# A change to a kernel

A Trainium2 kernel in raw Bass for eight cores. Each change is traced through the code before it is run; then its result is given, and at the end why.

## The inputs

From the reference program:

~~~python
D_MODEL = 1024
BATCH = 16
SEQ = 4096
DEPTH = 2
DEC_BATCH = 8
DEC_SEQ = 64
PAST_LEN = 4096
D_MIX = D_MODEL
POOL_WIDTH = D_MIX // 2
POOL_GROUPS = 4
POOL_GROUP_DIM = POOL_WIDTH // POOL_GROUPS
POOL_WINDOWS = (2, 4, 8, 16)
POOL_KEEP = max(POOL_WINDOWS) - 1
SGU_WIDTH = D_MIX - POOL_WIDTH
SGU_HEADS = 4
SGU_HEAD_DIM = SGU_WIDTH // SGU_HEADS
SGU_CHUNK = 128
D_IN = POOL_WIDTH + 2 * SGU_WIDTH
D_FF = 4 * D_MODEL
N_MOD = 6
EPS = 1e-6
def setup_inputs(seed: int = 0) -> dict:
    key = jax.random.key(seed)
    ks = jax.random.split(key, 20)
    f32 = jnp.float32
    nrm = lambda k, shape: jax.random.normal(k, shape, f32)
    return {
        "x_prompt": nrm(ks[0], (BATCH, SEQ, D_MODEL)),
        "x_sample": nrm(ks[1], (DEC_BATCH, DEC_SEQ, D_MODEL)),
        "state_pool": nrm(ks[2], (DEPTH, DEC_BATCH, POOL_KEEP, POOL_WIDTH)),
        "c_prompt": nrm(ks[3], (BATCH, D_MODEL)),
        "c_sample": nrm(ks[4], (DEC_BATCH, D_MODEL)),
        "w_ada": nrm(ks[5], (DEPTH, D_MODEL, N_MOD * D_MODEL)) * (0.5 * D_MODEL ** -0.5),
        "b_ada": nrm(ks[6], (DEPTH, N_MOD * D_MODEL)) * 0.02,
        "norm_mix_g": 1.0 + 0.05 * nrm(ks[7], (DEPTH, D_MODEL)),
        "w_in": nrm(ks[8], (DEPTH, D_MODEL, D_IN)) * D_MODEL ** -0.5,
        "w_pool": nrm(ks[9], (DEPTH, POOL_GROUPS, POOL_GROUP_DIM, POOL_GROUP_DIM)) * POOL_GROUP_DIM ** -0.5,
        "pool_scale": 1.0 + 0.1 * nrm(ks[10], (DEPTH, POOL_WIDTH)),
        "v_norm_g": 1.0 + 0.05 * nrm(ks[11], (DEPTH, SGU_WIDTH)),
        "v_norm_b": 0.02 * nrm(ks[12], (DEPTH, SGU_WIDTH)),
        "w_spatial": nrm(ks[13], (DEPTH, SGU_HEADS, SGU_CHUNK, SGU_CHUNK)) * SGU_CHUNK ** -0.5,
        "b_spatial": 1.0 + 0.1 * nrm(ks[14], (DEPTH, SGU_HEADS, SGU_CHUNK)),
        "w_out": nrm(ks[15], (DEPTH, D_MIX, D_MODEL)) * D_MIX ** -0.5,
        "norm_ffn_g": 1.0 + 0.05 * nrm(ks[16], (DEPTH, D_MODEL)),
        "w_ff1": nrm(ks[17], (DEPTH, D_MODEL, D_FF)) * D_MODEL ** -0.5,
        "w_ff2": nrm(ks[18], (DEPTH, D_FF, D_MODEL)) * D_FF ** -0.5,
        "final_norm_g": 1.0 + 0.05 * nrm(ks[19], (D_MODEL,)),
    }
~~~

## The kernel

This version passes the check below. Parts that the changes do not touch are left out, as marked.

~~~python
import numpy as np
from contextlib import ExitStack
import concourse.bass as bass
import concourse.mybir as mybir
from concourse.bass_utils import run_bass_kernel_spmd
F32 = mybir.dt.float32
BF16 = mybir.dt.bfloat16
AF = mybir.ActivationFunctionType
ALU = mybir.AluOpType
NCORES = 8
D = 1024
KD = 8
DEPTH = 2
SEQ = 4096
DEC = 64
NTOK = 2 * SEQ + DEC
TILE = 1024
TILEW = TILE + 64
SUB = 512
EPS = 1e-6
RING = 5
NTI = 8
NTL = NTI * DEPTH
NBANK = 8
NNF = 3
NRF = 2
POOL_W = (2, 4, 8, 16)
C_C = 0
C_BADA = 24
C_GMIX = 120
C_GFFN = 136
C_GFIN = 152
C_PSC = 160
C_GV = 168
C_BV = 176
C_INV = 184
NSMALL = 248
class Sub:
    def __init__(self, ti, s):
# ... lines 40 to 43 left out
        else:
# ... lines 45 to 48 left out
            self.g0 = self.b * SEQ + t0
        self.cn = min(128, self.n)
        self.nch = self.n // self.cn
def subs_of(ti):
    return [Sub(ti, s) for s in range(3 if ti == NTI - 1 else 2)]
# ... lines 54 to 71 left out
NORM_NO = {key: n for n, key in enumerate(norm_order())}
NORM_AT = list(norm_order())
H_NO = {key: n for n, key in enumerate(k for k in NORM_AT if k[2])}
def fin_no(i, s):
    if i // DEPTH == NTI - 1 and s:
        return 2 * (i // DEPTH) + 3 - s
    return 2 * (i // DEPTH) + s
def build_nc():
    nc = bass.Bass("TRN2", target_bir_lowering=False)
    dt_in = lambda n, s: nc.dram_tensor(n, s, F32, kind="ExternalInput").ap()
    dt_out = lambda n, s: nc.dram_tensor(n, s, F32, kind="ExternalOutput").ap()
    x_fm = dt_in("x_fm", [128, KD, NTOK])
    smallp_d = dt_in("smallp", [128, NSMALL])
    bsrow_d = dt_in("bsrow", [DEPTH, 512])
    gbrow_d = dt_in("gbrow", [DEPTH, 1024])
    maskt_d = dt_in("maskt", [128, 128])
    wspT_d = dt_in("wspT", [128, DEPTH * 4 * 128])
    wpool_d = dt_in("wpool_l", [128, DEPTH * 4 * 128])
    statein_d = dt_in("statein", [128, DEPTH * 4 * 16])
    w_ada = dt_in("w_ada", [DEPTH, D, 6 * D])
    w_in = dt_in("w_in", [DEPTH, D, 1536])
    w_out = dt_in("w_out", [DEPTH, D, D])
    w_ff1 = dt_in("w_ff1", [DEPTH, D, 4 * D])
    w_ff2 = dt_in("w_ff2", [DEPTH, 4 * D, D])
    y_fm = dt_out("y_fm", [128, KD, NTOK])
    pool_out = dt_out("pool_out", [128, 3 * DEPTH * 4 * 16])
    vout = dt_out("vout", [DEPTH, DEC, 512])
    wo_fold = nc.dram_tensor("wo_fold", [DEPTH, 2, 128, 4096], BF16).ap()
    with ExitStack() as es:
        sb = lambda n, s, d: es.enter_context(nc.sbuf_tensor(n, s, d))
        sem = lambda n: es.enter_context(nc.semaphore(n))
        xs = [sb("xs%d" % j, [128, KD, SUB], F32) for j in range(3)] + [sb("xs3", [128, KD, DEC], F32)]
        h = sb("h", [128, KD, TILEW], BF16)
        Z = sb("Z", [128, 16 * TILEW], BF16)
        hid = Z[:, :].rearrange("p (f t) -> p f t", f=16)
        yab = Z[:, 0:8 * TILEW].rearrange("p (k t) -> p k t", k=8)
        u_t = Z[:, 8 * TILEW:12 * TILEW].rearrange("p (k t) -> p k t", k=4)
        n_t = Z[:, 12 * TILEW:12 * TILEW + 2048].rearrange("p (c n) -> p c n", c=4)
        sf = [sb("sf%d" % j, [128, SUB], F32) for j in range(4)]
        sums = [[sb("sums%d%d" % (j, q), [128, SUB], BF16) for q in range(2)] for j in range(2)]
        rs = [sb("rs%d" % j, [128, SUB], F32) for j in range(2)]
        nf = [sb("nf%d" % j, [128, SUB], F32) for j in range(NNF)]
        rf = [sb("rf%d" % j, [128, SUB], F32) for j in range(NRF)]
        sgu = sb("sgu", [128, SUB], F32)
        vg = [sb("vg%d" % j, [128, 512], F32) for j in range(4)]
        a_sub = sb("a_sub", [128, 4, 32 + SUB], F32)
        pa = sb("pa", [128, 16 + SUB], F32)
        pb = sb("pb", [128, 16 + SUB], F32)
        fix16 = sb("fix16", [128, 16], F32)
        st6 = sb("st6", [128, 4, 6], F32)
        mv = sb("mv", [128, 4, 2], F32)
        sd = sb("sd", [128, 4], F32)
        ring = [sb("ring%d" % j, [128, 4096], BF16) for j in range(RING)]
        smallp = sb("smallp_sb", [128, NSMALL], F32)
        scb = sb("scb", [128, KD, 3], BF16)
        mod = sb("mod", [128, DEPTH, 48, 3], F32)
        gm1 = sb("gm1", [128, DEPTH, KD, 3], F32)
        gm2 = sb("gm2", [128, DEPTH, KD, 3], F32)
        WT = sb("WT", [128, DEPTH * 4, 128], BF16)
        maskb = sb("maskb", [128, 128], BF16)
        Bt = sb("Bt", [128, DEPTH * 4, 128], F32)
        wpool = sb("wpool", [128, DEPTH * 4, 128], BF16)
        wpraw = xs[2][:, 2:4, :]
        statein = sb("statein_sb", [128, DEPTH, 4, 16], F32)
        halo = sb("halo", [128, DEPTH, 4, 16], F32)
        halo_s = sb("halo_s", [128, DEPTH, 4, 16], F32)
        ones = sb("ones", [128, 128], BF16)
        ps = [es.enter_context(nc.psum_tensor("ps%d" % i, [128, 512], F32)) for i in range(8)]
        WTraw = Z[:, 0:1024].rearrange("p (a t) -> p a t", t=128)
        bsr = [xs[2][:, l, :] for l in range(DEPTH)]
        bank_full = [sem("bank_full%d" % b) for b in range(NBANK)]
        bank_free = [sem("bank_free%d" % b) for b in range(NBANK)]
        ring_full = [sem("ring_full%d" % j) for j in range(RING)]
        x_in = [[sem("x_in%d%d" % (j, k)) for k in range(KD)] for j in range(4)]
        y_out = [[sem("y_out%d%d" % (j, k)) for k in range(KD)] for j in range(4)]
        small_in, state_in, bs_in = sem("small_in"), sem("state_in"), sem("bs_in")
        wsp_in, wpool_in = sem("wsp_in"), sem("wpool_in")
        wpool_done, fold_stored = sem("wpool_done"), sem("fold_stored")
        ones_done, wt_done, bt_done, scb_done = sem("ones_done"), sem("wt_done"), sem("bt_done"), sem("scb_done")
        gm_done = sem("gm_done")
        sq_done, sum_step = sem("sq_done"), sem("sum_step")
        rs_inv, nf_done, h_done, fin_done = sem("rs_inv"), sem("nf_done"), sem("h_done"), sem("fin_done")
        halo_in, halo_out = sem("halo_in"), sem("halo_out")
        pad_done, pool_step, d_done, fix_step = sem("pad_done"), sem("pool_step"), sem("d_done"), sem("fix_step")
        st_done, mv_done = sem("st_done"), sem("mv_done")
        sd_ln, sd_inv = sem("sd_ln"), sem("sd_inv")
        n_done, yb_done, hid_done = sem("n_done"), sem("yb_done"), sem("hid_done")
        gb_loaded, gb_step, gb_done = sem("gb_loaded"), sem("gb_step"), sem("gb_done")
        pool_stored = [[sem("pool_stored%d%d" % (b, l)) for l in range(DEPTH)] for b in range(3)]
        v_stored = sem("v_stored")
        G = {}
        F1_NO = {}
        FREES = []
        FOLD_AT = {}
        def bank(key):
            G[key] = len(G)
            return G[key] % NBANK, G[key] // NBANK
        def full(key):
            return bank_full[G[key] % NBANK], G[key] // NBANK + 1
        def evicted(key):
            return bank_free[G[key] % NBANK], G[key] // NBANK + 1
        def col(c):
            return smallp[:, c:c + 1]
        def sub_no(i, s):
            return 2 * i + s + (1 if i == NTL - 1 else 0)
        def chunks_before(i, s):
            n = 4 * (2 * i + min(s, 2))
            return n + (1 if i == NTL - 1 else 0)
        def tensor_program(e):
            count = {"block": 0, "f1": 0}
            def block_ready(kk):
                i = count["block"]
                count["block"] += 1
                e.wait_ge(ring_full[i % RING], 16 * (i // RING + 1))
                return ring[i % RING][:, :].rearrange("p (k n) -> p k n", k=kk)
            def block_freed(key, at=None):
                if at is None:
                    FREES.append(key)
                else:
                    FREES.insert(at, key)
            def bank_ready(key):
                b, nb = bank(key)
                if nb:
                    e.wait_ge(bank_free[b], nb)
                return b
            def spatial_bias(l):
                b = bank_ready(("bt", l))
                for hh in range(4):
                    ins = e.matmul(ps[b][:, hh * 128:(hh + 1) * 128], ones[:, :], WT[:, l * 4 + hh, :], start=True, stop=True)
                ins.then_inc(bank_full[b], 1)
            def ada_block(l, j):
                blk = block_ready(8)
                b = bank_ready(("ada", l, j))
                for m in range(4):
                    for k in range(KD):
                        ins = e.matmul(ps[b][:, m * 3:m * 3 + 3], blk[:, k, m * 128:(m + 1) * 128], scb[:, k, :],
                                       start=k == 0, stop=k == KD - 1)
                ins.then_inc(bank_full[b], 1)
                block_freed(("ada", l, j))
            def stats(i, sub, which):
                n, no = sub.n, NORM_NO[(i, sub.s, which)]
                b = bank_ready(("st", i, sub.s, which))
                for q in range(2):
                    e.wait_ge(sum_step, 3 * (2 * no + q + 1))
                    ins = e.matmul(ps[b][:, :n], ones[:, :], sums[no % 2][q][:, :n], start=q == 0, stop=q == 1)
                ins.then_inc(bank_full[b], 1)
            def pool_in(i, sub, blk):
                for g in range(4):
                    b = bank_ready(("a", i, sub.s, g))
                    for k in range(KD):
                        ins = e.matmul(ps[b][:, :sub.n], blk[:, k, g * 128:(g + 1) * 128], h[:, k, sub.c0:sub.c0 + sub.n],
                                       start=k == 0, stop=k == KD - 1)
                    ins.then_inc(bank_full[b], 1)
            def gate_u(i, sub, blk):
                for m in range(4):
                    b = bank_ready(("u", i, sub.s, m))
                    for k in range(KD):
                        ins = e.matmul(ps[b][:, :sub.n], blk[:, k, m * 128:(m + 1) * 128], h[:, k, sub.c0:sub.c0 + sub.n],
                                       start=k == 0, stop=k == KD - 1)
                    ins.then_inc(bank_full[b], 1)
            def gate_v(i, sub, blk, c):
                t = sub.c0 + c * sub.cn
                b = bank_ready(("v", i, sub.s, c))
                for k in range(KD):
                    if c == 0:
                        e.wait_ge(h_done, 8 * H_NO[(i, sub.s, 1)] + k + 1)
                    ins = e.matmul(ps[b][0:sub.cn, :], h[:, k, t:t + sub.cn], blk[:, k, :], start=k == 0, stop=k == KD - 1)
                ins.then_inc(bank_full[b], 1)
            def spatial(i, sub):
                l, cn = i % DEPTH, sub.cn
                e.wait_ge(n_done, chunks_before(i, sub.s) + sub.nch)
                for hh in range(4):
                    b = bank_ready(("sp", i, sub.s, hh))
                    for c in range(sub.nch):
                        ins = e.matmul(ps[b][:, c * cn:(c + 1) * cn], n_t[0:cn, c, hh * 128:(hh + 1) * 128],
                                       WT[0:cn, l * 4 + hh, 0:cn], start=True, stop=True)
                    ins.then_inc(bank_full[b], 1)
            def fold(l, half, blk):
                for g in range(4):
                    b = bank_ready(("wo", l, half, g))
                    e.matmul(ps[b][:, :], wpool[:, l * 4 + g, :], blk[:, g, :], start=True, stop=True).then_inc(bank_full[b], 1)
            def out_proj(i, sub, m, blk):
                if m == 0:
                    e.wait_ge(d_done, 4 * (sub_no(i, sub.s) + 1))
                    e.wait_ge(yb_done, 4 * (sub_no(i, sub.s) + 1))
                if i < DEPTH and m % 4 == 0:
                    for g in range(4):
# ... lines 259 to 265 left out
            def ff_up(i, half, sub, fc, blk):
                b = bank_ready(("f1", i, half, sub.s, fc))
                F1_NO[(i, half, sub.s, fc)] = count["f1"]
                count["f1"] += 1
                c = fc % 4 * 128
                for k in range(KD):
                    if half == 0 and fc == 0:
                        e.wait_ge(h_done, 8 * H_NO[(i, sub.s, 2)] + k + 1)
                    ins = e.matmul(ps[b][:, :sub.n], blk[:, k, c:c + 128], h[:, k, sub.c0:sub.c0 + sub.n],
                                   start=k == 0, stop=k == KD - 1)
                ins.then_inc(bank_full[b], 1)
            def ff_down(i, half, sub, m, blk):
                if m == 0:
                    e.wait_ge(hid_done, F1_NO[(i, half, sub.s, 15)] + 1)
                b = bank_ready(("f2", i, half, sub.s, m))
                c = m % 2 * 128
                for fc in range(16):
                    ins = e.matmul(ps[b][:, :sub.n], blk[:, fc, c:c + 128], hid[:, fc, sub.c0:sub.c0 + sub.n],
                                   start=fc == 0, stop=fc == 15)
                ins.then_inc(bank_full[b], 1)
# ... lines 286 to 291 left out
            for i in range(NTL):
                ti, l = divmod(i, DEPTH)
                subs = subs_of(ti)
                A, B, C = subs[0], subs[1], (subs[2] if len(subs) > 2 else None)
# ... lines 296 to 320 left out
                if C:
                    gate_v(i, C, bV, 0)
                    pool_in(i, C, bA)
                    gate_u(i, C, bU)
                block_freed(("v", i, subs[-1].s, subs[-1].nch - 1), 4 if i == 0 else None)
                block_freed(("a", i, subs[-1].s, 3), 6 if i == 0 else None)
                block_freed(("u", i, subs[-1].s, 3))
# ... lines 328 to 424 left out
        def scalar_program(e):
            count = {"nf": 0, "rf": 0, "sq": 0}
            def table(name):
                e.preload_act_table_set(name)
            def square(i, sub, which, k):
                n, no = sub.n, count["sq"]
                count["sq"] += 1
                if k % 4 == 0 and no:
                    e.wait_ge(sum_step, 3 * (no // 4))
                if which == 2:
                    e.wait_ge(*evicted(("o", i, sub.s, k)))
                elif which == 1 and i % DEPTH == 0:
                    e.wait_ge(x_in[sub.xj][k], 16 if sub.sample else 16 * (sub.q // 3 + 1))
                else:
                    e.wait_ge(*evicted(("f2", i - which, 1, sub.s, k)))
                e.activation(out=sf[k % 4][:, :n], in_=xs[sub.xj][:, k, :n], func=AF.Square).then_inc(sq_done, 1)
            def root(i, sub, which):
                no, n = NORM_NO[(i, sub.s, which)], sub.n
                if no >= 2:
                    j, s, w = NORM_AT[no - 2]
                    if w:
                        e.wait_ge(nf_done, 8 * (H_NO[(j, s, w)] + 1))
                    else:
                        e.wait_ge(fin_done, 8 * (fin_no(j, s) + 1))
                key = ("st", i, sub.s, which)
                b, r = G[key] % NBANK, rs[no % 2]
                e.wait_ge(*full(key))
                e.activation(out=r[:, :n], in_=ps[b][:, :n], func=AF.Ln, bias=EPS, scale=1.0 / D).then_inc(bank_free[b], 1)
                e.wait_ge(*evicted(key))
                e.activation(out=r[:, :n], in_=r[:, :n], func=AF.Exp, scale=-0.5).then_inc(rs_inv, 1)
            def affine(i, sub, which, k):
                l, n, no = i % DEPTH, sub.n, count["nf"]
                gm, j0 = (gm1, 0) if which == 1 else (gm2, 24)
                count["nf"] += 1
                if k == 0:
                    if i < DEPTH:
                        e.wait_ge(gm_done, 2 * l + which)
                        e.wait_ge(*evicted(("ada", l, j0 // 4 + 1)))
                        e.wait_ge(*evicted(("ada", l, j0 // 4)))
                    if which == 2:
                        e.wait_ge(*full(("u", i, sub.s, 3)))
                    elif i > 0 and not (sub.sample and i == NTL - 2):
                        e.wait_ge(*full(("f1", i - 1, 1, sub.s, 15)))
                e.wait_ge(nf_done, no + 1)
                e.activation(out=h[:, k, sub.c0:sub.c0 + n], in_=nf[no % NNF][:, :n], func=AF.Identity,
                             bias=mod[:, l, j0 + k, sub.b:sub.b + 1], scale=gm[:, l, k, sub.b:sub.b + 1]).then_inc(h_done, 1)
            def pool_in(i, sub, g):
                b = G[("a", i, sub.s, g)] % NBANK
                if g == 0:
                    e.wait_ge(halo_in, sub_no(i, sub.s) + 1)
                e.wait_ge(*full(("a", i, sub.s, g)))
                e.activation(out=a_sub[:, g, 32:32 + sub.n], in_=ps[b][:, :sub.n], func=AF.Identity).then_inc(bank_free[b], 1)
            def gate_u(i, sub):
                for m in range(4):
                    b = G[("u", i, sub.s, m)] % NBANK
                    e.wait_ge(*full(("u", i, sub.s, m)))
                    e.activation(out=u_t[:, m, sub.c0:sub.c0 + sub.n], in_=ps[b][:, :sub.n], func=AF.Gelu).then_inc(bank_free[b], 1)
            def gate_v(i, sub, c):
                if c == 0:
                    if sub_no(i, sub.s):
                        e.wait_ge(n_done, chunks_before(i, sub.s))
                    if i == NTL - 1 and sub.s == 0:
                        e.wait_ge(v_stored, 16)
                b = G[("v", i, sub.s, c)] % NBANK
                e.wait_ge(*full(("v", i, sub.s, c)))
                e.activation(out=vg[c][0:sub.cn, :], in_=ps[b][0:sub.cn, :], func=AF.Gelu).then_inc(bank_free[b], 1)
            def gate_root(i, sub):
                no = sub_no(i, sub.s)
                e.wait_ge(mv_done, chunks_before(i, sub.s) + sub.nch)
                e.activation(out=sd[0:sub.cn, 0:sub.nch], in_=mv[0:sub.cn, 0:sub.nch, 1], func=AF.Ln, bias=EPS).then_inc(sd_ln, 1)
                e.wait_ge(sd_ln, no + 1)
                e.activation(out=sd[0:sub.cn, 0:sub.nch], in_=sd[0:sub.cn, 0:sub.nch], func=AF.Exp, scale=-0.5).then_inc(sd_inv, 1)
            def fold(l, half):
                j = FOLD_AT[(l, half)] % RING
                for g in range(4):
                    key = ("wo", l, half, g)
                    b = G[key] % NBANK
                    e.wait_ge(*full(key))
                    e.activation(out=ring[j][:, g * 512:(g + 1) * 512], in_=ps[b][:, :], func=AF.Identity).then_inc(bank_free[b], 1)
            def ff_relu(i, half, sub, fc):
                no = count["rf"]
                count["rf"] += 1
                b = G[("f1", i, half, sub.s, fc)] % NBANK
                if no >= NRF:
                    e.wait_ge(hid_done, no - NRF + 1)
                e.wait_ge(*full(("f1", i, half, sub.s, fc)))
                e.activation(out=rf[no % NRF][:, :sub.n], in_=ps[b][:, :sub.n], func=AF.Relu).then_inc(bank_free[b], 1)
            table("silu_and_others")
            e.wait_ge(small_in, 16)
            e.activation(out=scb[:, :, :], in_=smallp[:, C_C:C_C + 24].rearrange("p (k b) -> p k b", b=3),
                         func=AF.Silu).then_inc(scb_done, 1)
            table("natural_log_exp_and_others")
            first = Sub(0, 0)
            for k in range(KD):
                square(0, first, 1, k)
            root(0, first, 1)
            for k in range(KD):
                affine(0, first, 1, k)
            for k in range(KD):
                square(0, Sub(0, 1), 1, k)
            for i in range(NTL):
                ti, l = divmod(i, DEPTH)
                subs = subs_of(ti)
                A, B, C = subs[0], subs[1], (subs[2] if len(subs) > 2 else None)
                late = l == 0 and ti > 0
                if late:
                    table("gelu_and_others")
                    for k in range(4):
                        square(i, B, 1, k)
                    gate_v(i, A, 0)
                    gate_v(i, A, 1)
                    for k in range(4, 8):
                        square(i, B, 1, k)
                    gate_v(i, A, 2)
                    gate_v(i, A, 3)
                    table("natural_log_exp_and_others")
                    root(i, B, 1)
                    affine(i, B, 1, 0)
                    affine(i, B, 1, 1)
                    gate_root(i, A)
                    for g in range(4):
                        pool_in(i, A, g)
                        if g < 3:
                            affine(i, B, 1, 2 + 2 * g)
                            affine(i, B, 1, 3 + 2 * g)
                else:
                    root(i, B, 1)
                    table("gelu_and_others")
                    gate_v(i, A, 0)
                    gate_v(i, A, 1)
                    affine(i, B, 1, 0)
                    affine(i, B, 1, 1)
                    gate_v(i, A, 2)
                    affine(i, B, 1, 2)
                    affine(i, B, 1, 3)
                    gate_v(i, A, 3)
                    affine(i, B, 1, 4)
                    table("natural_log_exp_and_others")
                    affine(i, B, 1, 5)
                    pool_in(i, A, 0)
                    affine(i, B, 1, 6)
                    pool_in(i, A, 1)
                    affine(i, B, 1, 7)
                    gate_root(i, A)
                    pool_in(i, A, 2)
                    pool_in(i, A, 3)
                table("gelu_and_others")
                gate_u(i, A)
                if C:
                    for k in range(KD):
                        square(i, C, 1, k)
                for c in range(4):
                    gate_v(i, B, c)
                table("natural_log_exp_and_others")
                if C:
                    root(i, C, 1)
                pool_in(i, B, 0)
                pool_in(i, B, 1)
                gate_root(i, B)
                pool_in(i, B, 2)
                pool_in(i, B, 3)
                if C:
                    for k in range(KD):
                        affine(i, C, 1, k)
                table("gelu_and_others")
                gate_u(i, B)
                if C:
                    gate_v(i, C, 0)
                    for g in range(4):
                        pool_in(i, C, g)
                    gate_u(i, C)
                table("natural_log_exp_and_others")
                if C:
                    gate_root(i, C)
                if i < DEPTH:
                    fold(l, 0)
                    fold(l, 1)
                for k in range(KD):
                    square(i, A, 2, k)
                root(i, A, 2)
                for k in range(KD):
                    affine(i, A, 2, k)
                for k in range(KD):
                    square(i, B, 2, k)
                for fc in range(12):
                    ff_relu(i, 0, A, fc)
                    if fc == 3:
                        root(i, B, 2)
                    if fc == 4:
                        affine(i, B, 2, 0)
                    if 4 <= fc < 11:
                        affine(i, B, 2, fc - 3)
                if C:
                    for k in range(KD):
                        square(i, C, 2, k)
                for fc in range(12):
                    ff_relu(i, 0, B, fc)
                    if C and fc == 1:
                        root(i, C, 2)
                    if C and 2 <= fc < 10:
                        affine(i, C, 2, fc - 2)
                if C:
                    for fc in range(12):
                        ff_relu(i, 0, C, fc)
                for sub in subs:
                    for fc in range(12, 16):
                        ff_relu(i, 0, sub, fc)
                if late:
                    last = Sub(ti - 1, 1)
                    for k in range(KD):
                        square(i - 1, last, 0, k)
                    root(i - 1, last, 0)
                ahead = l == 1 and ti + 1 < NTI
                nxt = Sub(ti + 1, 0) if ahead else None
                for fb in range(4):
                    for sub in subs:
# ... lines 641 to 669 left out
        def vector_program(e):
            count = {"nf": 0, "fix": 0}
            def modulation(l, j):
                key = ("ada", l, j)
                b = G[key] % NBANK
                e.wait_ge(*full(key))
                c = C_BADA + l * 48 + j * 4
                e.tensor_tensor(out=mod[:, l, j * 4:j * 4 + 4, :], in0=ps[b][:, 0:12].rearrange("p (j b) -> p j b", b=3),
                                in1=smallp[:, c:c + 4].unsqueeze(2).to_broadcast([128, 4, 3]), op=ALU.add).then_inc(bank_free[b], 1)
            def norm_scale(l, which):
                gm, j0, c = (gm1, 8, C_GMIX + l * 8) if which == 1 else (gm2, 32, C_GFFN + l * 8)
                e.wait_ge(*evicted(("ada", l, j0 // 4)))
                e.wait_ge(*evicted(("ada", l, j0 // 4 + 1)))
                e.scalar_tensor_tensor(out=gm[:, l, :, :], in0=mod[:, l, j0:j0 + 8, :], scalar=1.0,
                                       in1=smallp[:, c:c + 8].unsqueeze(2).to_broadcast([128, 8, 3]), op0=ALU.add,
                                       op1=ALU.mult).then_inc(gm_done, 1)
            def sum_up(i, sub, which, k):
                if k % 4 == 0:
# ... lines 688 to 693 left out
                if k % 4 == 3:
                    if no >= 2:
                        j, s, w = NORM_AT[no - 2]
                        e.wait_ge(*full(("st", j, s, w)))
                    out = sums[no % 2][k // 4]
                else:
                    out = sf[0]
                e.tensor_tensor(out=out[:, :n], in0=sf[0][:, :n], in1=sf[k % 4][:, :n], op=ALU.add).then_inc(sum_step, 1)
            def norm_rows(i, sub, which, k):
                n, no, f = sub.n, NORM_NO[(i, sub.s, which)], count["nf"]
                count["nf"] += 1
                e.wait_ge(rs_inv, no + 1)
                if f >= NNF:
                    e.wait_ge(h_done, f - NNF + 1)
                e.tensor_tensor(out=nf[f % NNF][:, :n], in0=xs[sub.xj][:, k, :n], in1=rs[no % 2][:, :n],
                                op=ALU.mult).then_inc(nf_done, 1)
            def norm_final(i, sub, k):
                n, no, x = sub.n, NORM_NO[(i, sub.s, 0)], xs[sub.xj]
                e.wait_ge(rs_inv, no + 1)
                e.scalar_tensor_tensor(out=x[:, k, :n], in0=x[:, k, :n], scalar=col(C_GFIN + k), in1=rs[no % 2][:, :n],
                                       op0=ALU.mult, op1=ALU.mult).then_inc(fin_done, 1)
            def halo_before(i, sub):
                l, no = i % DEPTH, 4 * sub_no(i, sub.s)
                if no:
                    e.wait_ge(d_done, no)
                    e.wait_ge(halo_out, no // 4)
                if sub.sample:
                    e.wait_ge(state_in, 16)
                    e.tensor_copy(out=a_sub[:, :, 16:32], in_=statein[:, l, :, :]).then_inc(halo_in, 1)
                elif sub.start:
                    e.memset(a_sub[:, :, 16:32], 0.0).then_inc(halo_in, 1)
                else:
                    e.tensor_copy(out=a_sub[:, :, 16:32], in_=halo[:, l, :, :]).then_inc(halo_in, 1)
            def halo_after(i, sub):
                l = i % DEPTH
                if sub.s == 0 and i // DEPTH == 4:
                    e.wait_ge(pool_stored[0][l], 16)
                keep = halo_s if sub.sample else halo
                e.tensor_copy(out=keep[:, l, :, :], in_=a_sub[:, :, sub.n + 16:sub.n + 32]).then_inc(halo_out, 1)
            def pooling(i, sub, g):
                n, w = sub.n, 16 + sub.n
                dd = yab[:, g, sub.c0:sub.c0 + n]
                row, fin, size = a_sub[:, g, :], (pa, pb)[g % 2], POOL_W[g]
                done = 4 * sub_no(i, sub.s) + g
                e.wait_ge(*evicted(("a", i, sub.s, g)))
                if done:
                    e.wait_ge(d_done, done)
                else:
                    e.wait_ge(pad_done, 1)
                if g == 0:
                    e.tensor_tensor(out=fin[:, 1:w], in0=row[:, 17:16 + w], in1=row[:, 16:15 + w], op=ALU.add).then_inc(pool_step, 1)
                else:
                    e.tensor_tensor_scan(fin[:, 0:w], row[:, 16:16 + w], row[:, 16 - size:16 + w - size], 0.0, ALU.add,
                                         ALU.subtract).then_inc(pool_step, 1)
                e.wait_ge(pool_step, done + 1)
                a = row[:, 16:16 + w]
                diff = e.scalar_tensor_tensor(out=dd, in0=fin[:, 16:w], scalar=1.0 / POOL_W[g], in1=a[:, 16:w],
                                              op0=ALU.mult, op1=ALU.subtract)
                if sub.start:
                    diff.then_inc(fix_step, 1)
                    e.tensor_tensor(out=fix16[:, 0:15], in0=fin[:, 16:31],
                                    in1=smallp[:, C_INV + g * 16:C_INV + g * 16 + 15], op=ALU.mult).then_inc(fix_step, 1)
                    count["fix"] += 2
                    e.wait_ge(fix_step, count["fix"])
                    e.tensor_tensor(out=dd[:, 0:15], in0=fix16[:, 0:15], in1=a[:, 16:31], op=ALU.subtract).then_inc(d_done, 1)
                else:
                    diff.then_inc(d_done, 1)
            def gate_stats(i, sub, c):
                cn, no = sub.cn, chunks_before(i, sub.s)
                e.wait_ge(*evicted(("v", i, sub.s, c)))
                e.bn_stats(st6[0:cn, c, :], vg[c][0:cn, :]).then_inc(st_done, 1)
                e.wait_ge(st_done, no + c + 1)
                e.bn_aggr(mv[0:cn, c, :], st6[0:cn, c, :]).then_inc(mv_done, 1)
            def gate_norm(i, sub):
                l, cn, no = i % DEPTH, sub.cn, sub_no(i, sub.s)
                e.wait_ge(sd_inv, no + 1)
                if sub.s:
                    e.wait_ge(*full(("sp", i, sub.s - 1, 3)))
                for c in range(sub.nch):
                    e.tensor_scalar(n_t[0:cn, c, :], vg[c][0:cn, :], mv[0:cn, c, 0:1], sd[0:cn, c:c + 1], ALU.subtract,
                                    ALU.mult).then_inc(n_done, 1)
            def gate_result(i, sub):
                l, cn = i % DEPTH, sub.cn
                e.wait_ge(n_done, chunks_before(i, sub.s) + 1)
                e.tensor_scalar(vg[0][0:cn, :], vg[0][0:cn, :], mv[0:cn, 0, 0:1], sd[0:cn, 0:1], ALU.subtract,
                                ALU.mult).then_inc(gb_step, 1)
                e.wait_ge(gb_step, 2 * l + 1)
                e.wait_ge(gb_loaded, 32 * (l + 1))
                e.tensor_tensor(out=vg[0][0:cn, :], in0=vg[0][0:cn, :], in1=pa[0:cn, 0:512], op=ALU.mult).then_inc(gb_step, 1)
                e.wait_ge(gb_step, 2 * l + 2)
                e.tensor_tensor(out=vg[0][0:cn, :], in0=vg[0][0:cn, :], in1=pb[0:cn, 0:512], op=ALU.add).then_inc(gb_done, 1)
            def spatial(i, sub, hh):
                l, n, cn, nch = i % DEPTH, sub.n, sub.cn, sub.nch
                b = G[("sp", i, sub.s, hh)] % NBANK
                done = 4 * sub_no(i, sub.s) + hh
                if done:
                    e.wait_ge(yb_done, done)
                e.wait_ge(*full(("sp", i, sub.s, hh)))
                e.scalar_tensor_tensor(out=sgu[:, :n].rearrange("p (c t) -> p c t", c=nch),
                                       in0=ps[b][:, :n].rearrange("p (c t) -> p c t", c=nch), scalar=col(C_GV + l * 4 + hh),
                                       in1=Bt[:, l * 4 + hh, 0:cn].unsqueeze(1).to_broadcast([128, nch, cn]),
                                       op0=ALU.mult, op1=ALU.add).then_inc(bank_free[b], 1)
                e.wait_ge(*evicted(("sp", i, sub.s, hh)))
                e.wait_ge(*evicted(("u", i, sub.s, hh)))
                e.tensor_tensor(out=yab[:, 4 + hh, sub.c0:sub.c0 + n], in0=sgu[:, :n], in1=u_t[:, hh, sub.c0:sub.c0 + n],
                                op=ALU.mult).then_inc(yb_done, 1)
            def residual(key, sub, m, gate):
                n, x, l = sub.n, xs[sub.xj], key[1] % DEPTH
                b = G[key] % NBANK
                if key[1] < DEPTH:
                    e.wait_ge(*evicted(("ada", l, (gate + m) // 4)))
                e.wait_ge(*full(key))
                e.scalar_tensor_tensor(out=x[:, m, :n], in0=ps[b][:, :n], scalar=mod[:, l, gate + m, sub.b:sub.b + 1],
                                       in1=x[:, m, :n], op0=ALU.mult, op1=ALU.add).then_inc(bank_free[b], 1)
            def mixed(i, sub, m):
                residual(("o", i, sub.s, m), sub, m, 16)
            def channel(i, half, sub, m):
                residual(("f2", i, half, sub.s, m), sub, m, 40)
            def ff_square(i, half, sub, fc):
                no = F1_NO[(i, half, sub.s, fc)]
                e.wait_ge(*evicted(("f1", i, half, sub.s, fc)))
                e.tensor_tensor(out=hid[:, fc, sub.c0:sub.c0 + sub.n], in0=rf[no % NRF][:, :sub.n], in1=rf[no % NRF][:, :sub.n],
                                op=ALU.mult).then_inc(hid_done, 1)
            def spatial_weights():
                e.wait_ge(wsp_in, 32)
                e.tensor_tensor(out=WT[:, :, :], in0=WTraw, in1=maskb[:, :].unsqueeze(1).to_broadcast([128, DEPTH * 4, 128]),
                                op=ALU.mult).then_inc(wt_done, 1)
            def spatial_bias(l):
                b = G[("bt", l)] % NBANK
                e.wait_ge(bs_in, 32)
                e.wait_ge(*full(("bt", l)))
                for hh in range(4):
                    e.scalar_tensor_tensor(out=Bt[:, l * 4 + hh, :], in0=ps[b][:, hh * 128:(hh + 1) * 128],
                                           scalar=col(C_BV + l * 4 + hh), in1=bsr[l][:, hh * 128:(hh + 1) * 128],
                                           op0=ALU.mult, op1=ALU.add).then_inc(bt_done, 1)
                e.wait_ge(bt_done, 4 * (l + 1))
                e.memset(fix16[:, :], 0.0).then_inc(bank_free[b], 1)
            e.memset(ones[:, :], 1.0).then_inc(ones_done, 1)
            e.memset(a_sub[:, :, 0:16], 0.0).then_inc(pad_done, 1)
            e.wait_ge(small_in, 16)
            first = Sub(0, 0)
            for k in range(KD):
                sum_up(0, first, 1, k)
            for j in range(4):
                modulation(0, j)
            norm_scale(0, 1)
            for k in range(KD):
                norm_rows(0, first, 1, k)
            for k in range(KD):
                sum_up(0, Sub(0, 1), 1, k)
            for i in range(NTL):
                ti, l = divmod(i, DEPTH)
                subs = subs_of(ti)
                A, B, C = subs[0], subs[1], (subs[2] if len(subs) > 2 else None)
                late = l == 0 and ti > 0
                halo_before(i, A)
                if late:
                    for k in range(KD):
                        sum_up(i, B, 1, k)
                    for c in range(4):
                        gate_stats(i, A, c)
                    for k in range(KD):
                        norm_rows(i, B, 1, k)
                else:
                    for c in range(4):
                        norm_rows(i, B, 1, 2 * c)
                        norm_rows(i, B, 1, 2 * c + 1)
                        gate_stats(i, A, c)
                if i == 0:
                    spatial_weights()
                    e.wait_ge(wpool_in, 16)
                    for a in range(DEPTH * 4):
                        e.tensor_scalar(wpool[:, a, :], wpraw[:, a // 4, a % 4 * 128:(a % 4 + 1) * 128], col(C_PSC + a), None,
                                        ALU.mult).then_inc(wpool_done, 1)
                    modulation(0, 4)
                    modulation(0, 5)
                pooling(i, A, 0)
                gate_norm(i, A)
                for g in range(1, 4):
                    pooling(i, A, g)
                halo_after(i, A)
                halo_before(i, B)
                if C:
                    for k in range(KD):
                        sum_up(i, C, 1, k)
                if i == 0:
                    spatial_bias(0)
                    spatial_bias(1)
                for hh in range(4):
                    spatial(i, A, hh)
                for c in range(4):
                    gate_stats(i, B, c)
                pooling(i, B, 0)
                gate_norm(i, B)
                if C:
                    for k in range(KD):
                        norm_rows(i, C, 1, k)
                for g in range(1, 4):
                    pooling(i, B, g)
                halo_after(i, B)
                if C:
                    halo_before(i, C)
                    gate_stats(i, C, 0)
                    for g in range(4):
                        pooling(i, C, g)
                    halo_after(i, C)
                if i == 0:
                    for j in range(6, 10):
                        modulation(0, j)
                    norm_scale(0, 2)
                for hh in range(4):
                    spatial(i, B, hh)
                if C:
                    gate_norm(i, C)
                for m in range(8):
                    mixed(i, A, m)
                    if m > 1:
                        sum_up(i, A, 2, m - 1)
                sum_up(i, A, 2, 7)
                mixed(i, B, 0)
                for k in range(KD):
                    norm_rows(i, A, 2, k)
                    if k in (2, 4, 6):
                        mixed(i, B, k // 2)
                mixed(i, B, 4)
                sum_up(i, B, 2, 1)
                if C:
                    for hh in range(4):
                        spatial(i, C, hh)
                for m in range(5, 8):
                    mixed(i, B, m)
                    sum_up(i, B, 2, m - 3)
                for k in range(5, 8):
                    sum_up(i, B, 2, k)
                if C:
                    gate_result(i, C)
                    for m in range(8):
                        mixed(i, C, m)
                for fc in range(12):
                    if fc == 4:
                        norm_rows(i, B, 2, 0)
                    if 4 <= fc < 11:
                        norm_rows(i, B, 2, fc - 3)
                    ff_square(i, 0, A, fc)
                if C:
                    for k in range(KD):
                        sum_up(i, C, 2, k)
                for fc in range(12):
                    if C and 2 <= fc < 10:
                        norm_rows(i, C, 2, fc - 2)
                    ff_square(i, 0, B, fc)
                if C:
                    for fc in range(12):
                        ff_square(i, 0, C, fc)
                for sub in subs:
# ... lines 949 to 1025 left out
        def gpsimd_program(e):
            count = {"block": 0}
            def load(src, kk):
                i = count["block"]
                count["block"] += 1
                if i >= RING:
                    key = FREES[i - RING]
                    e.wait_ge(*full(key))
                    if key[0] == "o" and key[1] < DEPTH:
                        e.wait_ge(fold_stored, 32 * key[1] + 32)
                e.dma_start(out=ring[i % RING][:, :].rearrange("p (k n) -> p k n", k=kk), in_=src).then_inc(ring_full[i % RING], 16)
            def load_k(w, l, i):
                load(w[l, :, i * 512:(i + 1) * 512].rearrange("(k p) n -> p k n", p=128), 8)
            def load_f2(l, half, mb):
                load(w_ff2[l, half * 2048:(half + 1) * 2048, mb * 256:(mb + 1) * 256].rearrange("(f p) n -> p f n", p=128), 16)
# ... lines 1041 to 1091 left out
        def sync_program(e):
            def x_load(q, k):
                t = (q // 8) * SEQ + (q % 8) * SUB
                e.dma_start(out=xs[q % 3][:, k, :], in_=x_fm[:, k, t:t + SUB]).then_inc(x_in[q % 3][k], 16)
            def y_store(i, sub, k):
                e.wait_ge(fin_done, 8 * fin_no(i, sub.s) + k + 1)
                e.dma_start(out=y_fm[:, k, sub.g0:sub.g0 + sub.n], in_=xs[sub.xj][:, k, 0:sub.n]).then_inc(y_out[sub.xj][k], 16)
            def swap(i, sub):
                for k in range(KD):
                    y_store(i, sub, k)
                if sub.q + 3 < 2 * NTI:
                    for k in range(KD):
                        e.wait_ge(y_out[sub.xj][k], 16 * (sub.q // 3 + 1))
                        x_load(sub.q + 3, k)
            def pool_store(i, sub):
                l = i % DEPTH
                keep = halo_s if sub.sample else halo
                po = pool_out.rearrange("p (b l g c) -> p b l g c", b=3, l=DEPTH, g=4)[:, sub.b, l, :, :]
                e.wait_ge(halo_out, sub_no(i, sub.s) + 1)
                e.dma_start(out=po, in_=keep[:, l, :, :]).then_inc(pool_stored[sub.b][l], 16)
            def fold_store(l):
                for half in range(2):
                    for g in range(4):
                        e.wait_ge(*evicted(("wo", l, half, g)))
                    e.dma_start(out=wo_fold[l, half], in_=ring[FOLD_AT[(l, half)] % RING][:, :]).then_inc(fold_stored, 16)
# ... lines 1117 to 1133 left out
            for i in range(NTL):
                ti, l = divmod(i, DEPTH)
                subs = subs_of(ti)
                for sub in subs:
                    if sub.end:
                        pool_store(i, sub)
                    if sub.sample:
                        e.wait_ge(d_done, 4 * (sub_no(i, 2) + 1))
                        e.dma_start(out=pa[0:DEC, 0:512], in_=gbrow_d[l:l + 1, 0:512].partition_broadcast(DEC)).then_inc(gb_loaded, 16)
                        e.dma_start(out=pb[0:DEC, 0:512], in_=gbrow_d[l:l + 1, 512:1024].partition_broadcast(DEC)).then_inc(gb_loaded, 16)
                        e.wait_ge(gb_done, l + 1)
                        e.dma_start(out=vout[l, :, :], in_=vg[0][0:DEC, :]).then_inc(v_stored, 16)
                if i == 1:
                    fold_store(1)
# ... lines 1148 to 1169 left out
def _fm(v, nchunk):
    return np.ascontiguousarray(v.reshape(nchunk, 128).T)
def kernel(x_prompt, x_sample, state_pool, c_prompt, c_sample, w_ada, b_ada, norm_mix_g, w_in,
# ... lines 1173 to 1175 left out
    A = lambda a: np.ascontiguousarray(np.asarray(a, dtype=f32))
# ... lines 1177 to 1200 left out
    for i in range(NCORES):
        xt = np.concatenate([x_prompt[2 * i], x_prompt[2 * i + 1], x_sample[i]], axis=0)
        x_fm = np.ascontiguousarray(xt.reshape(NTOK, KD, 128).transpose(2, 1, 0))
        sp = shared_small.copy()
        cs = np.stack([c_prompt[2 * i], c_prompt[2 * i + 1], c_sample[i]], axis=0)
        sp[:, C_C:C_C + 24] = cs.reshape(3, KD, 128).transpose(2, 1, 0).reshape(128, 24)
        st = np.zeros((128, DEPTH, 4, 16), f32)
        st[:, :, :, 1:16] = state_pool[:, i].reshape(DEPTH, 15, 4, 128).transpose(3, 0, 2, 1)
        in_maps.append({
            "x_fm": x_fm, "smallp": sp, "bsrow": bsrow, "gbrow": gbrow, "maskt": maskt, "wspT": wspT,
            "wpool_l": wpool_l, "statein": np.ascontiguousarray(st.reshape(128, -1)),
            "w_ada": w_ada, "w_in": w_in, "w_out": w_out, "w_ff1": w_ff1, "w_ff2": w_ff2,
# ... lines 1213 to 1234 left out
~~~

## The check

Each version is built for the chip and then run in the instruction-level simulator with its race detector on. The run must end, and the outputs must be finite and agree with the reference within bounds. A version can fail by a data race, a semaphore race, a deadlock, NaN or inf, wrong values, a read of memory that it has not written, or a refusal by the build. The simulator fills memory that was never written with NaN and refuses most reads of bytes that still belong to an earlier tile. The race detector takes semaphore waits and drains, with what follows from them, as order. Queue order serves between TensorE's matmuls and transposes, except in the row-tile case below; on another engine it does not order a compute instruction's write after an earlier compute instruction's read, whatever the distance. It also counts as data races, when nothing orders them, two engines on one PSUM bank and 32-partition quadrant, reads included; two matmuls from different row tiles of one tiling mode into one bank and quadrant; and two Pool instructions in which different Q7 cores both read or both write the same 16 partitions, the cores being counted from each operand's start partition. A wait on an engine's compute instruction covers its earlier compute instructions. Most reads of SBUF or PSUM bytes last written under another tensor's name are refused, padding included.

## Change 1, to the kernel above

~~~diff
--- before.py
+++ after.py
@@ -121,6 +121,7 @@
         st6 = sb("st6", [128, 4, 6], F32)
         mv = sb("mv", [128, 4, 2], F32)
         sd = sb("sd", [128, 4], F32)
+        shift = sb("shift", [128, 4], F32)
         ring = [sb("ring%d" % j, [128, 4096], BF16) for j in range(RING)]
         smallp = sb("smallp_sb", [128, NSMALL], F32)
         scb = sb("scb", [128, KD, 3], BF16)
@@ -154,7 +155,7 @@
         halo_in, halo_out = sem("halo_in"), sem("halo_out")
         pad_done, pool_step, d_done, fix_step = sem("pad_done"), sem("pool_step"), sem("d_done"), sem("fix_step")
         st_done, mv_done = sem("st_done"), sem("mv_done")
-        sd_ln, sd_inv = sem("sd_ln"), sem("sd_inv")
+        sd_ln, sd_inv, shift_done = sem("sd_ln"), sem("sd_inv"), sem("shift_done")
         n_done, yb_done, hid_done = sem("n_done"), sem("yb_done"), sem("hid_done")
         gb_loaded, gb_step, gb_done = sem("gb_loaded"), sem("gb_step"), sem("gb_done")
         pool_stored = [[sem("pool_stored%d%d" % (b, l)) for l in range(DEPTH)] for b in range(3)]
@@ -501,6 +502,14 @@
                     b = G[key] % NBANK
                     e.wait_ge(*full(key))
                     e.activation(out=ring[j][:, g * 512:(g + 1) * 512], in_=ps[b][:, :], func=AF.Identity).then_inc(bank_free[b], 1)
+            def gate_norm(i, sub):
+                cn = sub.cn
+                e.wait_ge(shift_done, sub_no(i, sub.s) + 1)
+                if sub.s:
+                    e.wait_ge(*full(("sp", i, sub.s - 1, 3)))
+                for c in range(sub.nch):
+                    e.activation(out=n_t[0:cn, c, :], in_=vg[c][0:cn, :], func=AF.Identity, bias=shift[0:cn, c:c + 1],
+                                 scale=sd[0:cn, c:c + 1]).then_inc(n_done, 1)
             def ff_relu(i, half, sub, fc):
                 no = count["rf"]
                 count["rf"] += 1
@@ -542,6 +551,7 @@
                     affine(i, B, 1, 0)
                     affine(i, B, 1, 1)
                     gate_root(i, A)
+                    gate_norm(i, A)
                     for g in range(4):
                         pool_in(i, A, g)
                         if g < 3:
@@ -567,6 +577,7 @@
                     affine(i, B, 1, 7)
                     gate_root(i, A)
                     pool_in(i, A, 2)
+                    gate_norm(i, A)
                     pool_in(i, A, 3)
                 table("gelu_and_others")
                 gate_u(i, A)
@@ -582,6 +593,7 @@
                 pool_in(i, B, 1)
                 gate_root(i, B)
                 pool_in(i, B, 2)
+                gate_norm(i, B)
                 pool_in(i, B, 3)
                 if C:
                     for k in range(KD):
@@ -596,6 +608,7 @@
                 table("natural_log_exp_and_others")
                 if C:
                     gate_root(i, C)
+                    gate_norm(i, C)
                 if i < DEPTH:
                     fold(l, 0)
                     fold(l, 1)
@@ -764,14 +777,11 @@
                 e.bn_stats(st6[0:cn, c, :], vg[c][0:cn, :]).then_inc(st_done, 1)
                 e.wait_ge(st_done, no + c + 1)
                 e.bn_aggr(mv[0:cn, c, :], st6[0:cn, c, :]).then_inc(mv_done, 1)
-            def gate_norm(i, sub):
-                l, cn, no = i % DEPTH, sub.cn, sub_no(i, sub.s)
+            def gate_shift(i, sub):
+                cn, no = sub.cn, sub_no(i, sub.s)
                 e.wait_ge(sd_inv, no + 1)
-                if sub.s:
-                    e.wait_ge(*full(("sp", i, sub.s - 1, 3)))
-                for c in range(sub.nch):
-                    e.tensor_scalar(n_t[0:cn, c, :], vg[c][0:cn, :], mv[0:cn, c, 0:1], sd[0:cn, c:c + 1], ALU.subtract,
-                                    ALU.mult).then_inc(n_done, 1)
+                e.scalar_tensor_tensor(out=shift[0:cn, 0:sub.nch], in0=mv[0:cn, 0:sub.nch, 0], scalar=-1.0, in1=sd[0:cn, 0:sub.nch],
+                                       op0=ALU.mult, op1=ALU.mult).then_inc(shift_done, 1)
             def gate_result(i, sub):
                 l, cn = i % DEPTH, sub.cn
                 e.wait_ge(n_done, chunks_before(i, sub.s) + 1)
@@ -867,9 +877,8 @@
                                         ALU.mult).then_inc(wpool_done, 1)
                     modulation(0, 4)
                     modulation(0, 5)
-                pooling(i, A, 0)
-                gate_norm(i, A)
-                for g in range(1, 4):
+                gate_shift(i, A)
+                for g in range(4):
                     pooling(i, A, g)
                 halo_after(i, A)
                 halo_before(i, B)
@@ -883,8 +892,8 @@
                     spatial(i, A, hh)
                 for c in range(4):
                     gate_stats(i, B, c)
+                gate_shift(i, B)
                 pooling(i, B, 0)
-                gate_norm(i, B)
                 if C:
                     for k in range(KD):
                         norm_rows(i, C, 1, k)
@@ -904,7 +913,7 @@
                 for hh in range(4):
                     spatial(i, B, hh)
                 if C:
-                    gate_norm(i, C)
+                    gate_shift(i, C)
                 for m in range(8):
                     mixed(i, A, m)
                     if m > 1:
~~~

### Trace

1. Hunks in the diff's order.
- `shift` is added: [128, 4] F32 in SBUF, 16 bytes per partition.
- Semaphore `shift_done` is added.
- Scalar gains `gate_norm`: it waits on `shift_done` and, for `sub.s` nonzero, on the full count of `("sp", i, sub.s - 1, 3)`. It reads `vg`, `shift` and `sd`, writes `n_t`, and increments `n_done`.
- Scalar calls: late branch after `gate_root(i, A)`; other branch between `pool_in(i, A, 2)` and `pool_in(i, A, 3)`; for B between `pool_in` 2 and 3; for C after `gate_root(i, C)`.
- Vector `gate_norm` is replaced by `gate_shift`, which reads `mv` and `sd`, writes `shift` and increments `shift_done`. The sp wait leaves vector.
- Vector calls: A's shift before `pooling(i, A, 0)`, B's before `pooling(i, B, 0)`, C's in the old place.

2. Arithmetic and operands. Is the result the same? `shift = (mv0 * -1.0) * sd`, and then `sd*vg + shift = (vg - mean)*sd`. The Trainium skill's page on ScalarE activation LUTs gives `func(scale * in + bias)` with [128,1] pointer operands, and `affine` already uses that form with Identity. `shift[0:cn, c:c + 1]` and `sd[0:cn, c:c + 1]` are fp32 in SBUF. `in0=mv[0:cn, 0:sub.nch, 0]` has step 2 along the partition, with shape [cn, nch] like `sd` and the output. All are legal. The growth is 16 bytes, so no space sum is needed.

3. First writes. `shift` columns 0..nch-1 are written by `gate_shift` before `gate_norm` reads them, through `e.wait_ge(shift_done, sub_no(i, sub.s) + 1)`. For i=0, A: `sub_no` is 0 and the wait is 1; B waits for 2; i=1 waits for 3 and 4; i=2, A has `sub_no(2,0)=4` and waits for 5. The counts match one increment per sub.

4. Reuse of `shift`, `sd` and `mv`. Could `gate_shift` of B overwrite `shift` while scalar reads A's? It waits `sd_inv >= no + 1`, which B's `gate_root` increments after A's `gate_norm` on scalar, and a wait on an engine's compute instruction covers its earlier compute instructions. Could B's `bn_aggr` overwrite `mv` while A's shift reads it? B's `gate_stats` waits for `evicted(("v", ...))`; scalar's `gate_v(i, B, 0)` waits `n_done >= chunks_before`, so A's `gate_norm` is complete, and that waited for the shift. The same chain keeps B's `gate_root` from overwriting `sd` under A's reads. These close.

5. First trip, i=0, `late` false. Scalar: `root(B)`, the gate_v calls interleaved with affines 0..7, pool_in 0 and 1, `gate_root(A)`, `pool_in(i, A, 2)`, `gate_norm(A)` waiting for `shift_done` 1. Vector: the eight `norm_rows` interleaved with `gate_stats`, then setup work, then `gate_shift(A)` waiting for `sd_inv` 1. All eight affines of B precede scalar's `gate_norm`, so vector's `norm_rows` can reach k=7 and the shift is reached. No cycle is visible on these two engines. `pooling(i, A, 3)` later waits for pool_in 3, which follows `gate_norm`; the shift precedes all pooling, so that order is consistent.

6. B's trip. Scalar stops in `gate_norm(B)` after pool_in 2. Vector needs pool_in A 0..3, `gate_u(A)`, the sp matmuls of A, and `gate_stats(B)`; all the scalar work among these precedes the stop. `gate_shift(B)` is ahead of `pooling(i, B, 0)`, so nothing on vector before it needs `pool_in(i, B, 3)`. The tensor order is in left-out lines, so bank coupling there is not judged.

7. The late trip, i=2 (ti=1, l=0), is a different order. Scalar prints:
`affine(i, B, 1, 0)`, `affine(i, B, 1, 1)`, `gate_root(i, A)`, `gate_norm(i, A)`, and only then the loop with `pool_in(i, A, g)` and `affine(i, B, 1, 2 + 2 * g)`.
Vector prints: `sum_up` eight times, `gate_stats` four times, then `for k in range(KD): norm_rows(i, B, 1, k)`, and only afterwards `gate_shift(i, A)`. Can vector get through the eight `norm_rows` while scalar stands in `gate_norm(A)`?

8. With f0 the `nf` number of B's first row, `norm_rows` does `if f >= NNF: e.wait_ge(h_done, f - NNF + 1)` with NNF = 3. The count `no` in `affine` runs in the same order, since it waits `nf_done >= no + 1`, and `affine` alone increments `h_done`.
- k=0..2 need `h_done` f0-2..f0: rows of the earlier norm only.
- k=3 needs f0+1: affine 0.
- k=4 needs f0+2: affine 1.
- k=5 needs f0+3: affine 2.
Affines 0 and 1 are issued before `gate_norm`, so `h_done` can reach f0+2 and no further. Vector stops at k=5.

9. The other side: `gate_norm(i, A)` waits for `shift_done >= 5`. After i=0 and i=1 the count is 4. The fifth increment is the `gate_shift(i, A)` of i=2, placed after `norm_rows` k=7 in vector's in-order queue. Affine 2, which would raise `h_done` to f0+3, stands after `gate_norm` in scalar's in-order queue. The cycle is: scalar waits on `shift_done`, vector waits on `h_done`, and each increment stands behind the other wait.

10. Could another engine break it? `shift_done` is incremented only in `gate_shift`, and `h_done` only in scalar's `affine`. Neither wait depends on the left-out code. In the older order, scalar had only `gate_root` here, which waits on `mv_done`, and the `gate_stats` calls stand before `norm_rows` on vector; the new wait reaches past them. So the stop does not depend on timing.

11. Remaining places. C occurs only in the last tile. Its `gate_shift` comes after `spatial(i, B, hh)`, and scalar reaches `gate_norm(C)` after all pooling input, so vector's work before it is supplied. `gate_result` rewrites `vg[0]` only after `n_done` covers C's chunk. For `n_t` with `sub.s` nonzero, the moved sp wait guards the overwrite. For A, `n_t` overlays `hid` rows 12 and 13 in `Z`, read by the earlier layer's `ff_down`. The wait on `shift_done` covers vector's earlier printed work, but the lines for that layer's end are left out, so nothing is claimed.

12. Weighing. The certain fault is the cycle at i=2, which needs no particular timing and blocks the run. No printed line shows an earlier failure in i=0 or i=1: shift reuse, counts, operand forms and first writes all closed. The forecast is a deadlock in the first late tile, with scalar in `gate_norm(A)` and vector in `norm_rows` k=5.

Verdict before the run: it deadlocks (chance of passing: 3 in 100).

### Result

The version deadlocked.

~~~text
DeadlockException: Deadlock detected!
simulate(): machine quiescent with 5 timeline(s) still parked — deadlock:
  Core 0: DVE waits for ACT, ACT waits for DVE.
  Core 0: DVE is stuck at I-37264 (EventSemaphore, just before kernel.py:721): h_done (Sem201) is 74 and must be >= 75. ACT I-29197 (Activation, kernel.py:470) would add 1, but comes 9 instructions after I-29188, where ACT is stuck; 469 more instructions would add to it.
  Core 0: ACT is stuck at I-29188 (EventSemaphore, just before kernel.py:511): shift_done (Sem213) is 4 and must be >= 5. DVE I-37273 (TensorScalarPtr, kernel.py:783) would add 1, but comes 9 instructions after I-37264, where DVE is stuck; 29 more instructions would add to it.
  Core 0: SP is stuck at I-46475 (EventSemaphore, just before kernel.py:1107): fin_done (Sem202) is 8 and must be >= 9. DVE I-37602 (TensorScalarPtr, kernel.py:726) would add 1, but comes 338 instructions after I-37264, where DVE is stuck; 127 more instructions would add to it.
  Core 0: PL is stuck at I-45747 (EventSemaphore, just before kernel.py:1045): bank_full4 (Sem104) is 44 and must be >= 45. PE I-4316 (Matmult, kernel.py:239) would add 1, but comes 43 instructions after I-4273, where PE is stuck; 276 more instructions would add to it.
  Core 0: PE is stuck at I-4273 (EventSemaphore, just before kernel.py:239): bank_free1 (Sem109) is 43 and must be >= 44. ACT I-29195 (Activation, kernel.py:477) would add 1, but comes 7 instructions after I-29188, where ACT is stuck; 277 more instructions would add to it.
~~~

## Trying a fix

Steps 7 to 9 found this fault: DVE needs `h_done` 75 but sees 74, with f0 = 72 and k=5, while ACT needs `shift_done` 5 but sees 4 in the late `gate_norm(i, A)`. The repair has to put affine 2 to 4 ahead of that wait; placing it before the fourth `pool_in` matches the other branch.

~~~diff
--- before.py
+++ after.py
@@ -552,6 +552,7 @@
                     affine(i, B, 1, 1)
                     gate_root(i, A)
-                    gate_norm(i, A)
                     for g in range(4):
+                        if g == 3:
+                            gate_norm(i, A)
                         pool_in(i, A, g)
                         if g < 3:
~~~

All eight affines of B now precede the wait on `shift_done`, so `norm_rows` can finish and `gate_shift` can run; nothing on vector before it needs `pool_in(i, A, 3)`. Counts and space are unchanged. The remaining risk is a hidden race on `n_t`, whose rows overlay `hid`, in the left-out end of the earlier layer. The wait on `shift_done` follows vector's earlier residual work, which likely orders it. Chance of passing: 90 in 100.

The patched version passed the check.

The run confirms that the deadlock is gone and that the detector finds no race on `n_t` over `hid`; the patched version was not run on a chip. The patch cures the fault with no added wait. The repair did not have to move scalar's call, as was said before the run: by the printed code, `gate_shift(i, A)` issued on vector after `norm_rows` k=1 and before k=5 would also break this cycle; that was not run. Normalisation stays on scalar, but in the late branch A's now issues behind three `pool_in` calls and six more affines, which gives up its earlier place. The forecast's "likely orders it" was a guess at left-out lines. No printed line shows another place to mend.

## Why change 1 failed

The deciding rule is in-order issue per engine: a wait holds back all that is queued behind it. The Trainium skill's PSUM page calls the ScalarE and VectorE queues strict FIFO, and its hang page lists unsatisfiable waits as a cause. Before the change normalisation ran on vector, after its `norm_rows`, and in the late branch scalar's `gate_root(i, A)` waited on vector only for `mv_done`, raised ahead of them. A chip would hang too; it was not run.

The trace in hindsight. Steps 7 to 9 decided it, and they hold.

The result bears out step 10's answer that no other engine could break the cycle: PE, PL and SP are parked as well. It also bears out step 12 that nothing in i=0 or i=1 stops the run. Steps 6 and 11 left tensor order and the reuse of `n_t` over `hid` open because of left-out lines; the patched version, which keeps the rest of the change, shows no fault there in the simulator.

To carry over. When a step moves between two in-order engines and gains a wait on the other, check each call site separately: list what the other engine must issue before that increment, and whether any of it waits, through a ring of buffers such as the three `nf` rows, for work queued behind the new wait.
